# A change to a kernel

A Trainium2 kernel in Tile. Each change is traced through the code before it is run; then its result is given, and at the end why.

## The inputs

From the reference program:

~~~python
D_MODEL = 2048
BATCH = 1
SEQ = 256
DEPTH = 2
CHUNK = 64
N_MEM = 256
N_BRANCH = 4
BRANCH_WIDTH = D_MODEL // 4
HEAD_DIM = 128
N_HEADS = BRANCH_WIDTH // HEAD_DIM
IDX_HEADS = 8
IDX_DIM = 64
TOPK_MAX = 256
Q_BLOCK = 128
ROPE_BASE = 10000.0
EPS = 1e-6
W = BRANCH_WIDTH
SPLIT_SIZES = (W, W, W, W, IDX_HEADS * IDX_DIM, IDX_DIM, IDX_HEADS,
               W, W, W, W,
               W, W, W, W,
               W, W,
               N_BRANCH * D_MODEL)
IN_WIDTH = sum(SPLIT_SIZES)
kernel_name = 'hybrid_dsa_retnet_hgrn2_gated_block'
_drawn_inputs = setup_inputs
def setup_inputs(seed: int = 0) -> dict:
    key = jax.random.key(seed)
    ks = jax.random.split(key, 12)
    x = jax.random.normal(ks[0], (BATCH, SEQ, D_MODEL), jnp.float32)
    mem = jax.random.normal(ks[1], (BATCH, N_MEM, D_MODEL), jnp.float32)
    norm_g = 1.0 + 0.02 * jax.random.normal(ks[2], (DEPTH, D_MODEL), jnp.float32)
    w_in = jax.random.normal(ks[3], (DEPTH, D_MODEL, IN_WIDTH), jnp.float32) * D_MODEL ** -0.5
    qk_norm_g = 1.0 + 0.02 * jax.random.normal(ks[4], (DEPTH, 4, HEAD_DIM), jnp.float32)
    ret_norm_g = 1.0 + 0.02 * jax.random.normal(ks[5], (DEPTH, N_HEADS, HEAD_DIM), jnp.float32)
    hgrn_norm_g = 1.0 + 0.02 * jax.random.normal(ks[6], (DEPTH, N_HEADS, HEAD_DIM), jnp.float32)
    lb_logits = 0.5 * jax.random.normal(ks[7], (DEPTH, N_HEADS, HEAD_DIM), jnp.float32)
    w_mem_kv = jax.random.normal(ks[8], (DEPTH, D_MODEL, 2 * W), jnp.float32) * D_MODEL ** -0.5
    w_branch = jax.random.normal(ks[9], (DEPTH, N_BRANCH, W, D_MODEL), jnp.float32) * W ** -0.5
    w_out = jax.random.normal(ks[10], (DEPTH, D_MODEL, D_MODEL), jnp.float32) * D_MODEL ** -0.5
    return {'x': x, 'mem': mem, 'norm_g': norm_g, 'w_in': w_in, 'qk_norm_g': qk_norm_g,
            'ret_norm_g': ret_norm_g, 'hgrn_norm_g': hgrn_norm_g, 'lb_logits': lb_logits,
            'w_mem_kv': w_mem_kv, 'w_branch': w_branch, 'w_out': w_out}
def setup_inputs(seed=0):
    import zlib
    import numpy as np
    out = dict(_drawn_inputs(seed))
    spreads = {}
    factors = {'qk_norm_g': 8.0, 'ret_norm_g': 5.241, 'hgrn_norm_g': 5.611}
    for name, (base, spread) in spreads.items():
        noise = np.random.default_rng([zlib.crc32(name.encode()), seed]).standard_normal(out[name].shape)
        drawn = base * np.exp(spread * noise) if base else spread * noise
        out[name] = jnp.asarray(drawn.astype(out[name].dtype))
    for name, factor in factors.items():
        out[name] = (out[name] * factor).astype(out[name].dtype)
    return out
~~~

## The kernel

This version passes the check below.

~~~python
from collections import deque
from contextlib import ExitStack
import numpy as np
import concourse.bass as bass
import concourse.tile as tile
from concourse import mybir
from concourse._compat import with_exitstack
F32 = mybir.dt.float32
F32R = mybir.dt.float32r
U8 = mybir.dt.uint8
AF = mybir.ActivationFunctionType
OP = mybir.AluOpType
AX = mybir.AxisListType
DM, S, L, W, NH, HD, CH = 2048, 256, 2, 512, 4, 128, 64
NIH, NID, TOPK = 8, 64, 64
EPS = 1e-6
ISQ = HD ** -0.5
NEG, TAKEN, BETWEEN = -3.0e38, -3.3e38, -3.1e38
O_AQ, O_AK, O_AV, O_AZ, O_QI, O_KI = 0, 512, 1024, 1536, 2048, 2560
O_BQ, O_BK, O_BV, O_BZ = 2632, 3144, 3656, 4168
O_CF, O_CI, O_CQ, O_CZ = 4680, 5192, 5704, 6216
O_MQ, O_MZ, O_G = 6728, 7240, 7752
INW = O_G + 4 * DM
BR_ORDER = (2, 0, 3, 1)
CHUNKS = (
    [(O_CF, 512), (O_CQ, 512), (O_CI, 512), (O_CZ, 512)]
    + [(O_QI, 256), (O_QI + 256, 328), (O_AQ, 512), (O_AK, 512), (O_AV, 512), (O_AZ, 512)]
    + [(O_MQ, 512), (O_MZ, 512), (O_BQ, 512), (O_BK, 512), (O_BV, 512), (O_BZ, 512)]
    + [(O_G + n * DM + d * 512, 512) for d in range(4) for n in BR_ORDER]
)
CHUNK_AT, _o = {}, 0
for _c, _n in CHUNKS:
    CHUNK_AT[_c] = _o
    _o += DM * _n
assert _o == DM * INW
C_ID, C_D, C_COS, C_SIN, C_LEV = 0, 32, 32 + 1536, 32 + 1536 + 256, 32 + 1536 + 512
QUADS, FROM = (2, 8), (0, 1, 2, 0, 1, 0)
C_END = C_LEV + 16 + 48 * len(QUADS)
def shape_constants():
    c = np.zeros((128, C_END), np.float32)
    s = np.arange(128) % 32
    c[:, C_ID:C_ID + 32] = s[:, None] == np.arange(32)[None, :]
    log_g = np.log1p(-np.exp2(-5.0 - np.arange(NH)))
    t = np.arange(S)
    dist = np.abs(t[None, :] - t[:, None])
    seen = (t[:, None] // CH) <= (t[None, :] // CH)
    dec = np.where(seen[:, None, :], np.exp(log_g[None, :, None] * dist[:, None, :]), 0.0) * ISQ
    c[:, C_D:C_D + 1024] = dec[:128].reshape(128, 1024)
    c[:, C_D + 1024:C_D + 1536] = dec[128:, :, 128:].reshape(128, 512)
    inv = np.float32(10000.0) ** (-np.arange(0, HD, 2, dtype=np.float32) / np.float32(HD))
    ang = t.astype(np.float32)[:, None] * inv[None, :]
    cos, sin = np.cos(ang), np.sin(ang)
    for i in range(2):
        r = slice(128 * i, 128 * i + 128)
        c[:, C_COS + 128 * i:C_COS + 128 * i + 128] = np.concatenate([cos[r], cos[r]], 1)
        c[:, C_SIN + 128 * i:C_SIN + 128 * i + 128] = np.concatenate([-sin[r], sin[r]], 1)
    c[:, C_LEV:C_LEV + 16] = s[:, None] == 2 * np.arange(16)[None, :]
    for i, m in enumerate(QUADS):
        at, block = np.divmod(np.arange(48), 6 * m)
        start = 4 * m * at + m * np.array(FROM)[block // m]
        c[:, C_LEV + 16 + 48 * i:C_LEV + 64 + 48 * i] = (s[:, None] >= start) & (s[:, None] < start + m)
    return c
class Task:
    def __init__(self, steps):
        self.steps, self.done, self.value = steps, False, None
    def step(self):
        try:
            return next(self.steps) is not BLOCKED
        except StopIteration as e:
            self.done, self.value = True, e.value
            return True
BLOCKED = object()
MEM_ORDER = (
    ((0, 0), (1, 0), (0, 1), (1, 1), (0, 2), (0, 3), (1, 2), (1, 3)),
    ((0, 0), (0, 1), (0, 2), (0, 3), (1, 0), (1, 1), (1, 2), (1, 3)),
)
PAIR_ORDER = ((0, 0), (0, 1), (0, 2), (1, 0), (1, 1), (1, 2), (0, 3), (1, 3))
GEN, HL, RAW = 18, 4, 4
MOVES, STEPS, BANKS, WARM = 4, 2, 2, 9
class Stream:
    def __init__(self):
        self.loaded = self.cut = self.used = self.ticks = self.idle = self.banks = 0
        self.owed = self.due = self.sent = 0
        self.raw, self.parts, self.tasks, self.moves = deque(), deque(), [], deque()
    def add(self, steps):
        t = Task(steps)
        self.tasks.append(t)
        return t
    def rest(self, n):
        until = self.ticks + n
        while self.ticks < until:
            yield BLOCKED
    def bank(self):
        while self.banks == BANKS:
            yield BLOCKED
        self.banks += 1
    def free(self):
        self.banks -= 1
    def tick(self, part=1.0):
        self.ticks += part
        self.owed = min(self.owed + MOVES * part, MOVES)
        while self.owed >= 1 and self.moves:
            self.owed -= 1
            self.sent += 1
            self.moves.popleft()(self.sent)
    def pump(self, part):
        self.tick(part)
        self.due = min(self.due + STEPS * part, STEPS)
        for t in list(self.tasks):
            if self.due < 1:
                break
            self.due -= t.step()
            if t.done:
                self.tasks.remove(t)
    def finish(self, t):
        while not t.done:
            moved = t.step()
            if t.done:
                self.tasks.remove(t)
            elif not moved:
                ahead = self.tasks[:self.tasks.index(t)]
                if not any(u.step() for u in ahead):
                    self.tick()
                    self.idle += 1
                    assert self.idle < 1000
                self.tasks = [u for u in self.tasks if not u.done]
        return t.value
def gemm_plan(wmem, win, wbr, wout):
    p = []
    def add(src, off, n, nb=4):
        p.extend((src, off + b * 512 * n, n) for b in range(nb))
    for l in range(L):
        p.extend((wmem, (2 * l + i) * DM * 512 + b * 512 * 512, 512) for i, b in MEM_ORDER[l])
    def pair(*at):
        p.extend((src, off + b * 512 * 512, 512) for (src, off), b in ((at[i], b) for i, b in PAIR_ORDER))
    for l in range(L):
        pair(*((win, l * DM * INW + CHUNK_AT[c]) for c in (O_CF, O_CQ)))
        for c, n in CHUNKS[2:16]:
            add(win, l * DM * INW + CHUNK_AT[c], n)
        for d in range(4):
            for n in BR_ORDER:
                add(win, l * DM * INW + CHUNK_AT[O_G + n * DM + d * 512], 512)
                add(wbr, ((l * 4 + n) * 4 + d) * W * 512, 512, 1)
        pair(*((wout, (l * 4 + c) * DM * 512) for c in range(2)))
        for c in range(2, 4):
            add(wout, (l * 4 + c) * DM * 512, 512)
    return p
def wait_for(box, key):
    while key not in box:
        yield BLOCKED
    return box[key]
@with_exitstack
def trunk(ctx: ExitStack, tc: tile.TileContext, x, xt, memt, ng, qkg, hg, lbl, win, wmem, wbr, wout,
          cf, out):
    nc = tc.nc
    te, ve, ac, po, sy = nc.tensor, nc.vector, nc.scalar, nc.gpsimd, nc.sync
    cst = ctx.enter_context(tc.tile_pool(name="cst", bufs=1))
    wpool = ctx.enter_context(tc.tile_pool(name="wpool", bufs=HL))
    gen = ctx.enter_context(tc.tile_pool(name="gen", bufs=GEN))
    xtp = ctx.enter_context(tc.tile_pool(name="xtp", bufs=8))
    sml = ctx.enter_context(tc.tile_pool(name="sml", bufs=24))
    psg = ctx.enter_context(tc.tile_pool(name="psg", bufs=2, space=bass.MemoryType.PSUM))
    psb = ctx.enter_context(tc.tile_pool(name="psb", bufs=2, space=bass.MemoryType.PSUM))
    def G(shape, name, dt=F32):
        return gen.tile(shape, dt, tag="g", name=name)
    def SM(n, name):
        return sml.tile([128, n], F32, tag="s", name=name)
    def PB(name):
        return psb.tile([128, 1024], F32, tag="pb", name=name)
    def dram(t, off, pitch, n):
        return bass.AP(tensor=t.tensor, offset=t.offset + off, ap=[[pitch, 128], [1, n]])
    xs = cst.tile([128, 2, DM], F32, name="xs")
    csb = cst.tile([128, C_END], F32, name="csb")
    msb = cst.tile([128, C_END - C_LEV], U8, name="msb")
    ones = cst.tile([128, 32], F32, name="ones")
    ngs = cst.tile([128, L, 16], F32, name="ngs")
    qks = cst.tile([128, L, 4], F32, name="qks")
    hgs = cst.tile([128, 2, W], F32, name="hgs")
    lbs = cst.tile([128, L, NH], F32, name="lbs")
    nhalf = cst.tile([128, 1], F32, name="nhalf")
    ident = csb[:, C_ID:C_ID + 32]
    ve.memset(nhalf, -0.5)
    ve.memset(ones, 1.0)
    plan = gemm_plan(wmem, win, wbr, wout)
    stream = Stream()
    def load(fine=False):
        src, off, n = plan[stream.loaded]
        raw = wpool.tile([128, 4, n], F32, tag="raw", name="raw", bufs=RAW)
        stream.loaded += 1
        stream.raw.append((raw, n))
        def part(a, b):
            sy.dma_start(raw[:, a:b, :].rearrange("p k n -> p (k n)"), dram(src, off + a * n, 4 * n, (b - a) * n))
        if fine:
            return part
        part(0, 4)
    def split_weights(fine=False, then=None):
        raw, n = stream.raw[0]
        j = stream.cut % 2
        hi = wpool.tile([128, 2, n], F32R, tag="hi", name="whi")
        lo = wpool.tile([128, 2, n], F32R, tag="lo", name="wlo")
        for a, b in [(0, 1), (1, 2)] if fine else [(0, 2)]:
            r = raw[:, 2 * j + a:2 * j + b, :]
            ac.copy(hi[:, a:b, :], r)
            ve.tensor_sub(lo[:, a:b, :], r, hi[:, a:b, :].bitcast(F32))
            if then and a == 0:
                then()
        stream.parts.append((hi, lo))
        stream.cut += 1
        if j:
            stream.raw.popleft()
            if stream.loaded < len(plan):
                load()
    def gemms(lhs, outs, n, names, tail=False, order=None, then=None):
        tiles = [psg.tile([128, 2, 512], F32, tag="pg", name=name) for name in names]
        nb = len(lhs)
        for o, b in order or [(o, b) for o in range(len(outs)) for b in range(nb)]:
            if isinstance(lhs[b], Task):
                lhs[b] = stream.finish(lhs[b])
            ah, al = lhs[b]
            ps, (src, off) = tiles[o], outs[o]
            assert plan[stream.used // 2] == (src, off + b * 512 * n, n)
            for j in range(2):
                wh, wl = stream.parts.popleft()
                steps = [(k, t) for k in range(2) for t in range(2)]
                if tail and b == nb - 1 and j:
                    steps.sort(key=lambda kt: kt[1])
                for k, t in steps:
                    c = slice(t * 128, t * 128 + 128)
                    first, last = b == 0 and j == 0 and k == 0, b == nb - 1 and j == 1 and k == 1
                    te.matmul(ps[:, t, :n], ah[:, 2 * j + k, c], wh[:, k, :], start=first, stop=False)
                    te.matmul(ps[:, t, :n], ah[:, 2 * j + k, c], wl[:, k, :], start=False, stop=False)
                    te.matmul(ps[:, t, :n], al[:, 2 * j + k, c], wh[:, k, :], start=False, stop=last)
                stream.used += 1
                stream.pump(n / 512)
                if stream.cut < 2 * len(plan):
                    split_weights()
            if then and b == nb - 1:
                then[o](ps)
        return tiles
    def gemm(lhs, src, off, n, name, tail=False):
        return gemms(lhs, [(src, off)], n, [name], tail)[0]
    def split(src, pool, tag, name):
        hi = pool.tile([128, 4, 256], F32R, tag=tag, name=name + "h")
        lo = pool.tile([128, 4, 256], F32R, tag=tag, name=name + "l")
        ac.copy(hi, src)
        ve.tensor_sub(lo, src, hi.bitcast(F32))
        return hi, lo
    def split_scaled(src, g, pool, tag, name):
        hi = pool.tile([128, 4, 256], F32R, tag=tag, name=name + "h")
        lo = pool.tile([128, 4, 256], F32R, tag=tag, name=name + "l")
        for k in range(4):
            ac.activation(hi[:, k, :], src[:, k, :], AF.Copy, scale=g[:, k:k + 1])
            ve.scalar_tensor_tensor(lo[:, k, :], src[:, k, :], g[:, k:k + 1], hi.bitcast(F32)[:, k, :],
                                    op0=OP.mult, op1=OP.subtract)
        return hi, lo
    def rsq(ss, n, scale, name):
        v = SM(n, name + "v")
        ve.tensor_scalar(v, ss, scale, EPS, op0=OP.mult, op1=OP.add)
        r = SM(n, name + "r")
        po.tensor_tensor(r, v, nhalf.to_broadcast([128, n]), op=OP.pow)
        return r
    def fold(cuts, nb, name):
        inner = G([128, nb, 128], name + "i")
        at = 0
        for shape, src in cuts:
            n = int(np.prod(shape))
            part = inner[:, at:at + n, :]
            if len(shape) == 2:
                part = part.rearrange("p (a b) c -> p a b c", a=shape[0])
            ve.transpose(part, src)
            at += n
        yield from stream.rest(1)
        whole = G([128, nb, 128], name)
        def move(q, a, b):
            q.dma_start(whole[b, :, a], inner[a, :, b])
        cut = [slice(32 * i, 32 * i + 32) for i in range(4)]
        left = [(a, b) for a in cut for b in cut]
        def moved(i):
            move((po, sy)[i % 2], *left.pop())
        stream.moves.extend([moved] * 16)
        while left:
            yield BLOCKED
        yield from stream.rest(3)
        return whole
    def transposed(src, name):
        u = yield from fold([((4, 2), src.rearrange("p t (h c) -> p h t c", h=4))], 8, name)
        return u.rearrange("p (h t) c -> p h (t c)", h=4)
    def evac(ps, rs, name, n=512):
        u = G([128, 2, n], name)
        for t in range(2):
            if rs is None:
                ac.copy(u[:, t, :], ps[:, t, :n])
            else:
                ac.activation(u[:, t, :], ps[:, t, :n], AF.Copy, scale=rs[:, t:t + 1])
        return u
    def bc(a, n):
        return a[:, :, None].to_broadcast([128, a.shape[1], n])
    def normed_t(ps, rs, g, name):
        u = evac(ps, rs, name + "u")
        def turn():
            sq = G([128, 2, 512], name + "sq")
            ac.activation(sq, u, AF.Square)
            yield
            ss = SM(8, name + "ss")
            ve.reduce_sum(ss, sq.rearrange("p t (h d) -> p (t h) d", h=4), axis=AX.X)
            r = rsq(ss, 8, 1.0 / HD, name)
            yield
            qn = u.rearrange("p t (h d) -> p (t h) d", h=4)
            ve.tensor_mul(qn, qn, bc(r, HD))
            yield
            pt = yield from transposed(u, name + "pt")
            ac.activation(pt, pt, AF.Copy, scale=g)
            return pt
        return turn()
    def gate_path(ps, rs, name):
        sg = G([128, 2, 512], name + "sg")
        zs = G([128, 2, 512], name + "zs")
        for t in range(2):
            ac.activation(sg[:, t, :], ps[:, t, :], AF.Sigmoid, scale=rs[:, t:t + 1])
            ve.scalar_tensor_tensor(zs[:, t, :], ps[:, t, :], rs[:, t:t + 1], sg[:, t, :],
                                    op0=OP.mult, op1=OP.mult)
        return zs
    def branch_t(y, name):
        u = yield from transposed(y, name + "pt")
        return split(u, gen, "g", name)
    def head_norm(ps, zs, g, name):
        v = ps.rearrange("p (a d) -> p a d", a=8)
        zg = G([128, 2, 512], name + "zg")
        ve.tensor_tensor(zg, zs, g[:, None, :].to_broadcast([128, 2, W]), op=OP.mult)
        sq = G([128, 8, 128], name + "sq")
        ac.activation(sq, v, AF.Square)
        yield
        ss = SM(8, name + "ss")
        ve.reduce_sum(ss, sq, axis=AX.X)
        r = rsq(ss, 8, 1.0 / HD, name)
        yield
        y1 = G([128, 8, 128], name + "y1")
        ve.tensor_mul(y1, v, bc(r, HD))
        stream.free()
        y = G([128, 2, 512], name + "y")
        ve.tensor_tensor(y, y1.rearrange("p (t h) d -> p t (h d)", t=2), zg, op=OP.mult)
        yield
        return (yield from branch_t(y, name))
    def attend(box, names, keys, name):
        qt = yield from wait_for(box, names[0])
        kt = yield from wait_for(box, names[1])
        masks = None
        if names[4] is not None:
            masks = yield from wait_for(box, names[4])
        y = G([128, 2, 512], name + "y")
        for t in range(2):
            nk = keys[t]
            nb = nk // 128
            yield from stream.bank()
            lg = PB(f"{name}lg{t}")[:, :4 * nk].rearrange("p (h s) -> p h s", h=4)
            for h in range(4):
                te.matmul(lg[:, h, :], qt[:, h, t * 128:t * 128 + 128], kt[:, h, :nk], start=True, stop=True)
            yield
            if masks is not None:
                lm = G([128, 4, nk], f"{name}lm{t}")
                ve.tensor_add(lm, lg, masks[t][:, None, :].to_broadcast([128, 4, nk]))
                lg = lm
                stream.free()
            mx = SM(4, f"{name}mx{t}")
            ve.reduce_max(mx, lg, axis=AX.X)
            nm = SM(4, f"{name}nm{t}")
            ve.tensor_scalar(nm, mx, -ISQ, None, op0=OP.mult)
            yield
            p = G([128, 4, nk], f"{name}p{t}")
            sm = SM(4, f"{name}sm{t}")
            for h in range(4):
                ac.activation(p[:, h, :], lg[:, h, :], AF.Exp, bias=nm[:, h:h + 1], scale=ISQ,
                              accum_out=sm[:, h:h + 1])
            if masks is None:
                stream.free()
            yield
            rc = SM(4, f"{name}rc{t}")
            ve.reciprocal(rc, sm)
            pt = yield from fold([((4 * nb,), p.rearrange("p h (b s) -> p (h b) s", b=nb))], 4 * nb, f"{name}pT{t}")
            pt = pt.rearrange("p (h b) s -> p h (b s)", h=4)
            v = yield from wait_for(box, names[2])
            yield
            yield from stream.bank()
            ov = PB(f"{name}ov{t}")[:, :512].rearrange("p (h d) -> p h d", h=4)
            for h in range(4):
                for b in range(nb):
                    te.matmul(ov[:, h, :], pt[:, h, b * 128:b * 128 + 128], v[:, b, h * 128:h * 128 + 128],
                              start=b == 0, stop=b == nb - 1)
            yield
            on = G([128, 4, 128], f"{name}on{t}")
            ve.tensor_mul(on, ov, bc(rc, HD))
            stream.free()
            zs = yield from wait_for(box, names[3])
            ve.tensor_tensor(y[:, t, :], on.rearrange("p h d -> p (h d)"), zs[:, t, :], op=OP.mult)
            yield
        yield
        return (yield from branch_t(y, name))
    def selection(qi0, qi1, name):
        wv = SM(16, name + "w").rearrange("p (t h) -> p t h", t=2)
        ve.tensor_scalar(wv, qi1[:, :, 320:328], NIH ** -0.5, None, op0=OP.mult)
        kk = G([128, 2, 2, 64], name + "kk")
        ac.copy(kk, qi1[:, :, None, 256:320].to_broadcast([128, 2, 2, 64]))
        yield
        kit = yield from fold([((2,), kk.rearrange("p t a d -> p t (a d)"))], 2, name + "kt")
        kit = kit.rearrange("p t s -> p (t s)")
        qit = yield from fold([((2, 2), u[:, :, :256].rearrange("p t (b c) -> p b t c", b=2)) for u in (qi0, qi1)],
                              8, name + "qt")
        qit = qit.rearrange("p (b t) s -> p b (t s)", b=4)
        masks = []
        for t in range(2):
            nk = 128 * (t + 1)
            per = 1024 // nk
            sc = G([128, nk], f"{name}sc{t}")
            for g in range(8 // per):
                yield
                yield from stream.bank()
                ps = PB(f"{name}rp{t}{g}").rearrange("p (h s) -> p h s", h=per)
                for h in range(g * per, g * per + per):
                    j = (h % 2) * (per // 2) + (h % per) // 2
                    q = slice((h % 2) * 64, (h % 2) * 64 + 64)
                    te.matmul(ps[:, j, :], qit[q, h // 2, t * 128:t * 128 + 128], kit[q, :nk],
                              start=True, stop=True)
                rl = G([128, per, nk], f"{name}rl{t}{g}")
                ac.activation(rl, ps, AF.Relu, scale=NID ** -0.5)
                stream.free()
                for h in range(g * per, g * per + per):
                    j = (h % 2) * (per // 2) + (h % per) // 2
                    if h == 0:
                        ve.tensor_scalar(sc, rl[:, j, :], wv[:, t, h:h + 1], None, op0=OP.mult)
                    else:
                        ve.scalar_tensor_tensor(sc, rl[:, j, :], wv[:, t, h:h + 1], sc, op0=OP.mult, op1=OP.add)
            ve.memset(sc[0:64, nk - 64:nk], NEG)
            m8 = [SM(8, f"{name}m8{t}{i}") for i in range(2)]
            for i in range(TOPK // 8):
                yield
                ve.max(m8[i % 2], sc)
                ve.match_replace(sc, m8[i % 2], sc, TAKEN)
            mk = G([128, nk], f"{name}mk{t}")
            ve.tensor_scalar(mk, sc, BETWEEN, -1.0e30, op0=OP.is_gt, op1=OP.mult)
            masks.append(mk)
        return masks
    def rope_t(ps, rs, name):
        a = G([128, 2, 512], name + "a")
        b = G([128, 2, 512], name + "b")
        for t in range(2):
            pv = ps[:, t, :].rearrange("p (h d) -> p h d", h=4)
            av = a[:, t, :].rearrange("p (h d) -> p h d", h=4)
            bv = b[:, t, :].rearrange("p (h d) -> p h d", h=4)
            ct = csb[:, C_COS + 128 * t:C_COS + 128 * t + 128][:, None, :].to_broadcast([128, 4, 128])
            st = csb[:, C_SIN + 128 * t:C_SIN + 128 * t + 128][:, None, :].to_broadcast([128, 4, 128])
            ve.scalar_tensor_tensor(av, pv, rs[:, t:t + 1], ct, op0=OP.mult, op1=OP.mult)
            for lo, hi in ((0, 64), (64, 0)):
                ve.scalar_tensor_tensor(bv[:, :, lo:lo + 64], pv[:, :, hi:hi + 64], rs[:, t:t + 1],
                                        st[:, :, lo:lo + 64], op0=OP.mult, op1=OP.mult)
        ve.tensor_tensor(a, a, b, op=OP.add)
        def turn():
            yield
            return (yield from transposed(a, name + "pt"))
        return turn()
    def mix_values(blocks, v, name):
        ps = PB(name + "o").rearrange("p (t h d) -> p t h d", t=2, h=4)
        a00, a01, a11 = blocks
        for h in range(4):
            d = slice(h * 128, h * 128 + 128)
            te.matmul(ps[:, 0, h, :], a00(h), v[:, 0, d], start=True, stop=True)
        for h in range(4):
            d = slice(h * 128, h * 128 + 128)
            te.matmul(ps[:, 1, h, :], a01(h), v[:, 0, d], start=True, stop=False)
            te.matmul(ps[:, 1, h, :], a11(h), v[:, 1, d], start=False, stop=True)
        return ps.rearrange("p t h d -> p (t h d)")
    def retention_scores(qt, kt, name):
        yield from stream.bank()
        p0 = PB(name + "s0").rearrange("p (h t) -> p h t", h=4)
        for h in range(4):
            te.matmul(p0[:, h, :], kt[:, h, 0:128], qt[:, h, :], start=True, stop=True)
        s0 = G([128, 4, 256], name + "s0s")
        ve.tensor_mul(s0, p0, csb[:, C_D:C_D + 1024].rearrange("p (h t) -> p h t", h=4))
        stream.free()
        yield
        yield from stream.bank()
        p1 = PB(name + "s1")[:, :512].rearrange("p (h t) -> p h t", h=4)
        for h in range(4):
            te.matmul(p1[:, h, :], kt[:, h, 128:256], qt[:, h, 128:256], start=True, stop=True)
        s1 = G([128, 4, 128], name + "s1s")
        ve.tensor_mul(s1, p1, csb[:, C_D + 1024:C_D + 1536].rearrange("p (h t) -> p h t", h=4))
        stream.free()
        return (lambda h: s0[:, h, 0:128]), (lambda h: s0[:, h, 128:256]), (lambda h: s1[:, h, :])
    def hgrn_scores(uf, uq, lb, olb, name):
        f = yield from transposed(uf, name + "f")
        ac.activation(f, f, AF.Sigmoid)
        for h in range(4):
            ve.tensor_scalar(f[:, h, :], f[:, h, :], olb[:, h:h + 1], lb[:, h:h + 1], op0=OP.mult, op1=OP.add)
        yield
        kd = G([128, 4, 256], name + "k")
        ve.tensor_scalar(kd, f, -1.0, 1.0, op0=OP.mult, op1=OP.add)
        q0 = yield from transposed(uq, name + "q0")
        qd = G([128, 4, 256], name + "q")
        ve.tensor_mul(qd, q0, f)
        yield
        kf, qf = (u.rearrange("p h t -> p (h t)") for u in (kd, qd))
        tot = f.rearrange("p h t -> p (h t)")
        def decayed(m, tot):
            nb = 512 // m
            tv = tot.rearrange("p (b two) -> p b two", two=2)
            qv = qf.rearrange("p (b two j) -> p b two j", two=2, j=m)
            kv = kf.rearrange("p (b two j) -> p b two j", two=2, j=m)
            ve.tensor_mul(qv[:, :, 1, :], qv[:, :, 1, :], tv[:, :, 0:1].to_broadcast([128, nb, m]))
            ve.tensor_mul(kv[:, :, 0, :], kv[:, :, 0, :], tv[:, :, 1:2].to_broadcast([128, nb, m]))
            if m == 64:
                return None
            nt = G([128, nb], f"{name}T{m}")
            ve.tensor_mul(nt, tv[:, :, 0], tv[:, :, 1])
            return nt
        strips = [slice(32 * i, 32 * i + 32) for i in range(4)]
        def eight(mask, *shape):
            return mask[:, None].to_broadcast([128, 8, *shape])
        own = G([128, 1024], name + "own")
        ve.tensor_mul(own, q0.rearrange("p h t -> p (h t)"), kf)
        yield
        near = G([128, 512], name + "near")
        ve.tensor_mul(near, qf.rearrange("p (b two) -> p b two", two=2)[:, :, 1],
                      kf.rearrange("p (b two) -> p b two", two=2)[:, :, 0])
        a = G([128, 8, 128], name + "A")
        po.memset(a, 0.0)
        yield from stream.rest(2)
        yield from stream.bank()
        ps = PB(name + "dg")
        for i, st in enumerate(strips):
            te.matmul(ps[st, 0:256].rearrange("p (g t) -> p g t", g=8), ones,
                      own.rearrange("p (g i t) -> p g i t", g=8, i=4)[:, :, i, :], start=True, stop=True)
        for i, st in enumerate(strips):
            te.matmul(ps[st, 512:640].rearrange("p (g t) -> p g t", g=8), ones,
                      near.rearrange("p (g i t) -> p g i t", g=8, i=4)[:, :, i, :], start=True, stop=True)
        in32 = G([128, 8, 32], name + "in")
        ve.tensor_mul(in32, ps[:, 0:256].rearrange("p (g t) -> p g t", g=8), eight(ident, 32))
        ve.copy_predicated(in32.rearrange("p g (b two) -> p g b two", two=2)[:, :, :, 1], eight(msb[:, 0:16], 16),
                           ps[:, 512:640].rearrange("p (g b) -> p g b", g=8))
        stream.free()
        yield
        tot = decayed(1, tot)
        for i, m in enumerate(QUADS):
            n = 8 // m
            yield
            mask = msb[:, 16 + 48 * i:64 + 48 * i].rearrange("p (n x) -> p n x", n=n)
            vs = []
            for half in range(2):
                qv = qf[:, 512 * half:512 * half + 512].rearrange("p (n b j) -> p n b j", b=4, j=m)
                dv = tot.rearrange("p (h n b) -> p h n b", h=2, b=4)[:, half]
                vt = G([128, 16 * n, 6, m], f"{name}V{half}")
                ac.copy(vt[:, :, 0:3, :], qv[:, :, 1:4, :])
                ve.tensor_mul(vt[:, :, 3:5, :], qv[:, :, 2:4, :],
                              dv[:, :, 1:3, None].to_broadcast([128, 16 * n, 2, m]))
                ve.tensor_mul(vt[:, :, 5, :], vt[:, :, 4, :], dv[:, :, 1:2].to_broadcast([128, 16 * n, m]))
                vs.append(vt.rearrange("p (g n) b j -> p g (n b j)", g=4))
            yield from stream.rest(2)
            yield from stream.bank()
            ps = PB(f"{name}l{i}")[:, :384].rearrange("p (g c) -> p g c", g=8)
            for g in range(8):
                for i, st in enumerate(strips):
                    te.matmul(ps[st, g, :], kd[:, g // 2, (g % 2) * 128 + 32 * i:(g % 2) * 128 + 32 * i + 32],
                              vs[g // 4][:, g % 4, 48 * i:48 * i + 48], start=True, stop=True)
            pv = ps.rearrange("p g (n x) -> p g n x", n=n)
            av = in32.rearrange("p g (n x) -> p g n x", n=n)
            for t0, at, w in ((1, 0, 3), (2, 3, 2), (3, 5, 1)):
                ve.copy_predicated(av[:, :, :, t0 * m:], eight(mask[:, :, at * m:(at + w) * m], n, w * m),
                                   pv[:, :, :, at * m:(at + w) * m])
            stream.free()
            yield
            tot = decayed(m, tot)
            yield
            tot = decayed(2 * m, tot)
        yield
        for st in strips:
            ve.tensor_copy(a[st, :, st], in32[st])
        vs = []
        for half in range(2):
            qv = qf[:, 512 * half:512 * half + 512].rearrange("p (n b j) -> p n b j", b=4, j=32)
            dv = tot.rearrange("p (h n b) -> p h n b", h=2, b=4)[:, half]
            vt = G([128, 4, 6, 32], f"{name}V{half}")
            ac.copy(vt[:, :, 0:4:3, :], qv[:, :, 1:3, :])
            ac.copy(vt[:, :, 5, :], qv[:, :, 3, :])
            ve.tensor_mul(vt[:, :, 1:5:3, :], qv[:, :, 2:4, :], dv[:, :, 1:3, None].to_broadcast([128, 4, 2, 32]))
            ve.tensor_mul(vt[:, :, 2, :], vt[:, :, 4, :], dv[:, :, 1:2].to_broadcast([128, 4, 32]))
            vs.append(vt.rearrange("p g b j -> p g (b j)"))
        yield from stream.rest(2)
        yield from stream.bank()
        ps = PB(name + "l2").rearrange("p (g t) -> p g t", g=8)
        for g in range(8):
            for i, (c, w) in enumerate(((0, 96), (96, 64), (160, 32))):
                te.matmul(ps[strips[i], g, 128 - w:], kd[:, g // 2, (g % 2) * 128 + 32 * i:(g % 2) * 128 + 32 * i + 32],
                          vs[g // 4][:, g % 4, c:c + w], start=True, stop=True)
        for i, w in enumerate((96, 64, 32)):
            ac.copy(a[strips[i], :, 128 - w:], ps[strips[i], :, 128 - w:])
        stream.free()
        yield
        tot = decayed(32, tot)
        yield
        decayed(64, tot)
        yield from stream.rest(3)
        yield from stream.bank()
        ps = PB(name + "x")[:, :512].rearrange("p (h t) -> p h t", h=4)
        for h in range(4):
            te.matmul(ps[:, h, :], kd[:, h, 0:128], qd[:, h, 128:256], start=True, stop=True)
        ax = G([128, 4, 128], name + "AX")
        ac.copy(ax, ps)
        stream.free()
        return (lambda h: a[:, 2 * h, :]), (lambda h: ax[:, h, :]), (lambda h: a[:, 2 * h + 1, :])
    def split_pieces(hi, lo, raw, cuts):
        for k0, k1 in cuts:
            ac.copy(hi[:, k0:k1, :], raw[:, k0:k1, :])
            ve.tensor_sub(lo[:, k0:k1, :], raw[:, k0:k1, :], hi[:, k0:k1, :].bitcast(F32))
    def split_later(raw, after, name):
        yield from stream.rest(after)
        return split(raw, gen, "g", name)
    warm = G([128, 128], "warm")
    ve.memset(warm, 0.0)
    heat = PB("heat")
    for i in range(WARM):
        te.matmul(heat[:, :128], warm, warm, start=True, stop=True)
    memr = [G([128, 4, 256], "memr") for b in range(4)]
    ac.dma_start(memr[0][:, 0:1, :], memt[:, 0:1, :])
    for i in range(2):
        part = load(True)
        for k in range(4):
            part(k, k + 1)
            if i == 0 and k in (1, 2):
                sy.dma_start(memr[0][:, k:2 * k, :], memt[:, k:2 * k, :])
    sy.dma_start(memr[1], memt[:, 4:8, :])
    load()
    load()
    for b in (2, 3):
        sy.dma_start(memr[b], memt[:, 4 * b:4 * b + 4, :])
    hi = G([128, 4, 256], "memh", F32R)
    lo = G([128, 4, 256], "meml", F32R)
    ve.tensor_copy(hi[:, 0:1, :], memr[0][:, 0:1, :])
    def rest_of_pair():
        ve.tensor_sub(lo[:, 0:1, :], memr[0][:, 0:1, :], hi[:, 0:1, :].bitcast(F32))
        split_pieces(hi, lo, memr[0], [(1, 2)])
    split_weights(True, rest_of_pair)
    split_pieces(hi, lo, memr[0], [(2, 4)])
    for i in range(3):
        split_weights(True)
    memx = [(hi, lo)] + [stream.add(split_later(memr[b], 3 * b - 2, "mem")) for b in range(1, 4)]
    box = {}
    def keep(key, steps):
        box[key] = yield from steps
    def first_constants():
        yield from stream.rest(1)
        sy.dma_start(ngs, ng)
        sy.dma_start(csb[:, :C_D], cf[:, :C_D])
        yield from stream.rest(2)
        sy.dma_start(qks, qkg)
        sy.dma_start(lbs, lbl)
    def first_turned(b):
        yield from stream.rest(3 + 4 * b)
        raw = G([128, 4, 256], "xr")
        sy.dma_start(raw, xt[:, 4 * b:4 * b + 4, :])
        yield from stream.rest(7)
        return split_scaled(raw, ngs[:, 0, 4 * b:4 * b + 4], xtp, "xt", f"x0{b}")
    ssq0 = SM(8, "ssq0")
    def first_squares(c):
        yield from stream.rest(19 + 2 * c)
        sy.dma_start(xs[:, :, c * 512:c * 512 + 512], x[:, :, c * 512:c * 512 + 512])
        yield from stream.rest(7)
        for t in range(2):
            sq = G([128, 512], "xsq")
            ac.activation(sq, xs[:, t, c * 512:c * 512 + 512], AF.Square,
                          accum_out=ssq0[:, t * 4 + c:t * 4 + c + 1])
    def last_constants():
        yield from stream.rest(27)
        sy.dma_start(csb[:, C_D:], cf[:, C_D:])
        yield from stream.rest(7)
        po.tensor_copy(msb, csb[:, C_LEV:C_END])
        lower_bounds()
    lbv = cst.tile([128, L, NH], F32, name="lbv")
    olb = cst.tile([128, L, NH], F32, name="olb")
    def lower_bounds():
        mx, e, sm = SM(4, "lbm"), SM(8, "lbe").rearrange("p (l h) -> p l h", l=2), SM(4, "lbsum")
        ve.tensor_max(mx, lbs[:, 0, :], lbs[:, 1, :])
        for l in range(L):
            ve.tensor_sub(e[:, l, :], lbs[:, l, :], mx)
        ac.activation(e, e, AF.Exp)
        ve.tensor_add(sm, e[:, 0, :], e[:, 1, :])
        ve.reciprocal(sm, sm)
        for l in range(L):
            ve.tensor_mul(e[:, l, :], e[:, l, :], sm)
        ve.tensor_sub(lbv[:, 0, :], e[:, 0, :], e[:, 0, :])
        ve.tensor_add(sm, e[:, 0, :], e[:, 1, :])
        ve.tensor_sub(lbv[:, 1, :], sm, e[:, 0, :])
        ve.tensor_scalar(olb, lbv, -1.0, 1.0, op0=OP.mult, op1=OP.add)
    def rms(ssq, l):
        s2 = SM(2, f"ss{l}")
        ve.reduce_sum(s2, ssq.rearrange("p (t c) -> p t c", t=2), axis=AX.X)
        return rsq(s2, 2, 1.0 / DM, f"rs{l}")
    def scale_of(ssq, ready, l):
        while not all(t.done for t in ready):
            yield BLOCKED
        return rms(ssq, l)
    stream.add(first_constants())
    xh = [stream.add(first_turned(b)) for b in range(4)]
    rs = stream.add(scale_of(ssq0, [stream.add(first_squares(c)) for c in range(4)], 0))
    stream.add(last_constants())
    for l in range(L):
        def keys_of(ps, l=l):
            stream.add(keep(f"mk{l}", normed_t(ps, None, qks[:, l, 3:4], f"mk{l}")))
        def values_of(ps, l=l):
            box[f"mv{l}"] = evac(ps, None, f"mv{l}")
        gemms(memx, [(wmem, (2 * l + i) * DM * 512) for i in range(2)], 512, ["mk", "mv"], order=MEM_ORDER[l],
              then=[keys_of, values_of])
    for l in range(L):
        sy.dma_start(hgs.rearrange("p a b -> p (a b)"), hg[l].partition_broadcast(128))
        def proj(c0, n=512, name="u"):
            return gemm(xh, win, l * DM * INW + CHUNK_AT[c0], n, name)
        def key(n, l=l):
            return f"{n}{l}"
        def mixed(scores, v, z, g, name):
            sc = yield from wait_for(box, key(scores))
            vt = yield from wait_for(box, key(v))
            zs = yield from wait_for(box, key(z))
            yield
            yield from stream.bank()
            return (yield from head_norm(mix_values(sc, vt, name), zs, g, name + "n"))
        def retain():
            q = yield from wait_for(box, key("bq"))
            k = yield from wait_for(box, key("bk"))
            return (yield from retention_scores(q, k, "b"))
        br = {}
        early = []
        def scaled(name, l=l):
            def take(ps):
                if isinstance(early[0], Task):
                    early[0] = stream.finish(early[0])
                early.append(evac(ps, early[0], name))
            return take
        early.append(rs)
        gemms(xh, [(win, l * DM * INW + CHUNK_AT[c]) for c in (O_CF, O_CQ)], 512, ["u", "u"], order=PAIR_ORDER,
              then=[scaled("uf"), scaled("uq")])
        rs, uf, uq = early
        stream.add(keep(key("cs"), hgrn_scores(uf, uq, lbv[:, l, :], olb[:, l, :], "c")))
        br[2] = stream.add(mixed("cs", "ci", "cz", hgs[:, 1, :], "c"))
        box[key("ci")] = evac(proj(O_CI), rs, "ci")
        box[key("cz")] = gate_path(proj(O_CZ), rs, "cz")
        qi0 = evac(proj(O_QI, 256), rs, "qi0", 256)
        qi1 = evac(proj(O_QI + 256, 328), rs, "qi1", 328)
        stream.add(keep(key("ix"), selection(qi0, qi1, "ix")))
        stream.add(keep(key("aq"), normed_t(proj(O_AQ), rs, qks[:, l, 0:1], "aq")))
        stream.add(keep(key("ak"), normed_t(proj(O_AK), rs, qks[:, l, 1:2], "ak")))
        br[0] = stream.add(attend(box, [key(n) for n in ("aq", "ak", "av", "az", "ix")], (128, 256), "a"))
        box[key("av")] = evac(proj(O_AV), rs, "av")
        box[key("az")] = gate_path(proj(O_AZ), rs, "az")
        stream.add(keep(key("mq"), normed_t(proj(O_MQ), rs, qks[:, l, 2:3], "mq")))
        br[3] = stream.add(attend(box, [key("mq"), f"mk{l}", f"mv{l}", key("mz"), None], (256, 256), "m"))
        box[key("mz")] = gate_path(proj(O_MZ), rs, "mz")
        stream.add(keep(key("bq"), rope_t(proj(O_BQ), rs, "bq")))
        stream.add(keep(key("bk"), rope_t(proj(O_BK), rs, "bk")))
        stream.add(keep(key("bs"), retain()))
        br[1] = stream.add(mixed("bs", "bv", "bz", hgs[:, 0, :], "b"))
        box[key("bv")] = evac(proj(O_BV), rs, "bv")
        box[key("bz")] = gate_path(proj(O_BZ), rs, "bz")
        def merged(acc, d):
            u = yield from transposed(acc, "mgp")
            return split(u, gen, "g", f"mg{d}")
        mg = []
        for d in range(4):
            acc = G([128, 2, 512], f"acc{d}")
            for i, n in enumerate(BR_ORDER):
                pg = proj(O_G + n * DM + d * 512)
                gt = G([128, 2, 512], "gate")
                for t in range(2):
                    ac.activation(gt[:, t, :], pg[:, t, :], AF.Sigmoid, scale=rs[:, t:t + 1])
                if isinstance(br[n], Task):
                    br[n] = stream.finish(br[n])
                pb = gemm([br[n]], wbr, ((l * 4 + n) * 4 + d) * W * 512, 512, "bw")
                if i == 0:
                    ve.tensor_mul(acc, pb, gt)
                else:
                    ve.tensor_mul(gt, pb, gt)
                    ve.tensor_tensor(acc, acc, gt, op=OP.add)
            mg.append(stream.add(merged(acc, d)))
        def turned(c, xc, nssq, l=l):
            u = yield from transposed(xc, "xp")
            r = split_scaled(u, ngs[:, l + 1, 4 * c:4 * c + 4], xtp, "xt", f"x1{c}")
            for t in range(2):
                sq = G([128, 512], "xsq")
                ac.activation(sq, xc[:, t, :], AF.Square, accum_out=nssq[:, t * 4 + c:t * 4 + c + 1])
            return r
        if l + 1 < L:
            nssq = SM(8, "ssq1")
        nx = []
        def added(c, l=l):
            def take(ps):
                for t in range(2):
                    xc = xs[:, t, c * 512:c * 512 + 512]
                    ve.tensor_add(xc, ps[:, t, :], xc)
                    if l == L - 1:
                        sy.dma_start(out[:, t, c * 512:c * 512 + 512], xc)
                if l + 1 < L:
                    nx.append(stream.add(turned(c, xs[:, :, c * 512:c * 512 + 512], nssq)))
            return take
        wo = [(wout, (l * 4 + c) * DM * 512) for c in range(4)]
        gemms(mg, wo[:2], 512, ["wo", "wo"], order=PAIR_ORDER, then=[added(0), added(1)])
        for c in (2, 3):
            added(c)(gemm(mg, *wo[c], 512, "wo", tail=l == L - 1 and c == 3))
        if l + 1 < L:
            xh, rs = nx, stream.add(scale_of(nssq, list(nx), 1))
def _cols(w, chunks):
    parts = [w[:, c:c + n].reshape(-1, 4, 128, n).transpose(0, 2, 1, 3).reshape(-1) for c, n in chunks]
    return np.concatenate(parts)
def _layout(inputs):
    a = {k: np.asarray(v) for k, v in inputs.items()}
    flat = [(c, 512) for c in range(0, DM, 512)]
    x = a["x"][0]
    r = {
        "x": x.reshape(2, 128, DM).transpose(1, 0, 2),
        "xt": x.T.reshape(16, 128, S).transpose(1, 0, 2),
        "memt": a["mem"][0].T.reshape(16, 128, S).transpose(1, 0, 2),
        "ng": a["norm_g"].reshape(L, 16, 128).transpose(2, 0, 1),
        "qkg": a["qk_norm_g"].transpose(2, 0, 1),
        "hg": np.stack([a["ret_norm_g"].reshape(L, W), a["hgrn_norm_g"].reshape(L, W)], 1).reshape(L, 2 * W),
        "lbl": a["lb_logits"].transpose(2, 0, 1),
        "win": np.concatenate([_cols(a["w_in"][l], CHUNKS) for l in range(L)]),
        "wmem": np.concatenate([_cols(a["w_mem_kv"][l], flat[:2]) for l in range(L)]),
        "wbr": np.concatenate([_cols(a["w_branch"][l, n], flat) for l in range(L) for n in range(4)]),
        "wout": np.concatenate([_cols(a["w_out"][l], flat) for l in range(L)]),
    }
    r["cf"] = shape_constants()
    return {k: np.ascontiguousarray(v) for k, v in r.items()}
def kernel(**inputs):
    import concourse.bacc as bacc
    from concourse.bass_utils import run_bass_kernel_spmd
    nc = bacc.Bacc("TRN2", target_bir_lowering=False, num_devices=1)
    arrays, args = {}, []
    for name, v in _layout(inputs).items():
        arrays[f"in_{name}"] = v
        args.append(nc.dram_tensor(f"in_{name}", v.shape, mybir.dt.from_np(v.dtype), kind="ExternalInput").ap())
    args.append(nc.dram_tensor("out_0", (128, 2, DM), F32, kind="ExternalOutput").ap())
    with tile.TileContext(nc, schedule_with_timeline_sim=True) as tc:
        with tc.manual_schedule(engines=None):
            trunk(tc, *args)
    r = run_bass_kernel_spmd(nc, [arrays], core_ids=[0])
    got = r.results[0]["out_0"]
    return np.ascontiguousarray(got.transpose(1, 0, 2)).reshape(1, S, DM)
~~~

## The check

Each version is built for the chip and then run in the instruction-level simulator with its race detector on. The run must end, and the outputs must be finite and agree with the reference within bounds. A version can fail by a data race, a semaphore race, a deadlock, NaN or inf, wrong values, a read of memory that it has not written, or a refusal by the build. The simulator fills memory that was never written with NaN and refuses most reads of bytes that still belong to an earlier tile. Tile gives a tile its slot at its first write; tiles of one tag take their slots in the order in which the code first writes them, while other ready work may be reordered; a deadlock over slots is found when the kernel is built.

## Change 1, to the kernel above

~~~diff
--- before.py
+++ after.py
@@ -295,6 +295,16 @@
         return u
     def bc(a, n):
         return a[:, :, None].to_broadcast([128, a.shape[1], n])
+    def halved(src, name):
+        n = src.shape[2]
+        hi, lo = G([128, 4, n], name + "hi", F32R), G([128, 4, n], name + "lo", F32R)
+        ac.copy(hi, src)
+        yield
+        ve.tensor_sub(lo, src, hi.bitcast(F32))
+        return hi, lo
+    def triple(out, w, x):
+        for i, (a, b) in enumerate(((0, 0), (0, 1), (1, 0))):
+            te.matmul(out, w[a], x[b], start=i == 0, stop=i == 2)
     def normed_t(ps, rs, g, name):
         u = evac(ps, rs, name + "u")
         def turn():
@@ -348,13 +358,22 @@
         if names[4] is not None:
             masks = yield from wait_for(box, names[4])
         y = G([128, 2, 512], name + "y")
+        ks = None
         for t in range(2):
             nk = keys[t]
             nb = nk // 128
+            if nk == 256:
+                qs = yield from halved(qt[:, :, t * 128:t * 128 + 128], f"{name}q{t}")
+                if ks is None:
+                    ks = yield from halved(kt, name + "k")
+                yield
             yield from stream.bank()
             lg = PB(f"{name}lg{t}")[:, :4 * nk].rearrange("p (h s) -> p h s", h=4)
             for h in range(4):
-                te.matmul(lg[:, h, :], qt[:, h, t * 128:t * 128 + 128], kt[:, h, :nk], start=True, stop=True)
+                if nk == 256:
+                    triple(lg[:, h, :], [u[:, h, :] for u in qs], [u[:, h, :] for u in ks])
+                else:
+                    te.matmul(lg[:, h, :], qt[:, h, t * 128:t * 128 + 128], kt[:, h, :nk], start=True, stop=True)
             yield
             if masks is not None:
                 lm = G([128, 4, nk], f"{name}lm{t}")
@@ -469,10 +488,13 @@
             te.matmul(ps[:, 1, h, :], a11(h), v[:, 1, d], start=False, stop=True)
         return ps.rearrange("p t h d -> p (t h d)")
     def retention_scores(qt, kt, name):
+        ks = yield from halved(kt[:, :, 0:128], name + "k")
+        qs = yield from halved(qt, name + "q")
+        yield
         yield from stream.bank()
         p0 = PB(name + "s0").rearrange("p (h t) -> p h t", h=4)
         for h in range(4):
-            te.matmul(p0[:, h, :], kt[:, h, 0:128], qt[:, h, :], start=True, stop=True)
+            triple(p0[:, h, :], [u[:, h, :] for u in ks], [u[:, h, :] for u in qs])
         s0 = G([128, 4, 256], name + "s0s")
         ve.tensor_mul(s0, p0, csb[:, C_D:C_D + 1024].rearrange("p (h t) -> p h t", h=4))
         stream.free()
~~~

### Trace

1. The diff, in order.
   - `halved`: two new F32R tiles of tag "g" with shape [128,4,n], `hi` on ScalarE and `lo` on VectorE, with a yield between.
   - `triple`: three matmuls into one PSUM slice.
   - `attend`: when `nk == 256`, splits a 128-column slice of `qt` every t and `kt` once, adds yields before `stream.bank()`, and uses `triple` for the logits.
   - `retention_scores`: splits `kt[:, :, 0:128]` and all of `qt` before its first bank, and uses `triple` for `p0`. `p1` stays fp32.
   - No pool, bufs or PSUM tile is changed.

2. Shapes. `qt` and `kt` come from `transposed`, as `p h (t c)`, so both are [128,4,256]. `src.shape[2]` is 128 for the query slice and 256 for `kt`. In `attend` the stationary operand is [128,128], the moving one [128,256], and `lg[:, h, :]` is [128,256]. In retention the stationary operand is the 128-column `ks` and the moving one the 256-column `qs`, filling `p0[:, h, :]` of 256. Everything matches.

3. Operand rules. `hi` and `lo` are SBUF tiles written by engines that produce F32R for `split` in the same form, and both operands of each new matmul are F32R. No PSUM operand goes to GpSimd, and `tensor_sub` takes two SBUF inputs, both starting at partition 0. Legal.

4. Do two accumulation groups collide in one bank? `lg` and `p0` are 1024 fp32, two banks; heads 0 and 1 share the first, 2 and 3 the second. The Trainium skill says that a `start` matmul clears the written bits of the whole bank in the quadrants it writes, and that TensorE writes land in issue order. For h=0 the three matmuls carry start T,F,F and stop F,F,T, and only then does h=1 start. Head 0's data stays, and nothing accumulates onto it again. Heads 2 and 3 repeat this. Closed by the loop nesting: `triple` is complete per head.

5. Which products are formed? Pairs (0,0),(0,1),(1,0) give hi·hi, hi·lo, lo·hi. For the `a` branch `w` is `qs` and `x` is `ks`; for retention `w` is `ks` and `x` is `qs`, in the order of the lines replaced. The dropped lo·lo is second order, as in the three matmuls of `gemms`. With gains of 8 the logits are large, but the remaining error is a small fraction near that of the projections feeding them. The values hold.

6. Is anything read before it is written? In `attend`, `ks = None` precedes the t loop. For keys (128,256), t=0 takes the plain branch and t=1 makes both `qs` and `ks`. For (256,256), t=0 makes `ks` and t=1 reuses it with a fresh `qs`. `hi` is written before the yield and `lo` after; the matmuls come after both returns. The comprehension's `u` is local. Every byte read is written under its own name.

7. Can the yields upset the PSUM bank count? `halved` finishes before `stream.bank()` in both places, so no bank is held during the new work. `finish` counts a plain yield as progress, so the idle assertion is not approached.

8. Do the 18 slots of tag "g" still suffice? Each slot is 4 KiB and even the half-size tiles take one. A rough timeline of layer 0, with four moves and two steps per tick and a fold of about 8 ticks: projections end at AQ 49, AK 57, AV 65, AZ 73, MQ 81, MZ 89, BQ 97, BK 105, BV 113, BZ 121. HGRN scores finish near 56, the `c` split near 68.

9. The `a` branch at t=1, near tick 83. Live: memory keys and values of both layers 4, `c` halves 2, `aq`, `ak`, one mask, `av`, `az`, `y`: 12. `qs` adds 2, after which `aq` is dead: 13. `ks` adds 2: 15, then `ak` dies. The `mq` turn beside it adds its `u` and `sq`, or fold inner and whole: about 17. `lm` is written after the logits, when `qs` and `ks` have had their last read. It fits.

10. The `m` branch at t=0, near 96. Live, among others: `mk1`, `mv1`, `mv0`, `mk0` 4, `c` 2, `mz`, `mq`. `qs` and `ks` bring 4 more, the rope tiles `a` and `b` of `bq` 2 more. At t=1, near 108: `mk1`, `mv1`, `mv0` 3, `ks` 2, `c` 2, `a` halves 2, `y`, `mz`, `mq`, `bq`: 13, the `bk` fold 15, `qs` 17. `mk0` died at the split of `kt`, so keeping `ks` costs one slot net across the loop.

11. Retention, near 114, which adds four tiles while `kt` and `qt` both remain for `p1`. Live: `mk1`, `mv1`, `mv0` 3, `c` 2, `a` halves 2, `m` `y` and `mz` 2, the pT1 fold's inner and whole 2, `bq`, `bk`, `bv`: 14. `ks` 2 and `qs` 2 bring 18. The fold's inner dies at its last move, about tick 115, while the last `lo` is written about then. `s0` comes after the `p0` matmuls, the last readers of all four new tiles. The count reaches 18 at worst and does not exceed it; the timeline is approximate to a tile or so. `bz`'s two tiles come at 121, after those four are gone. In layer 1 `mk0` and `mv0` are gone, so it is looser.

12. Ordering. All new tiles are pool tiles, so Tile generates the waits: ScalarE copy to VectorE subtract, both to TensorE, and release after the last reader. The new reads of `qt` and `kt` follow the folds' DMAs by the same tracking. No hand-written semaphore is involved.

13. Weighing. Arithmetic, PSUM groups and shapes close with lines. The riskiest new access is the first write of the last retention `qs` tile against 18 slots. By step 11's count it closes, since the 14 tiles live before the four splits make 18 with them, though with almost no spare slot. The forecast is a pass, with a slot deadlock at build as the remaining danger.

Verdict before the run: it passes the check (chance of passing: 69 in 100).

### Result

The version passed the check. It also gave the right result on a Trainium2 chip.

## Why change 1 passed

A near version deadlocked:

~~~text
DeadlockException: Deadlock detected!
Tile azzs_2755 (needed by I-2757, InstTensorScalarPtr from kernel.py::337) is waiting for a slot of tag 'g' of pool 'gen' (bufs=18); all of that tag's slots are held by akhi_2725, aklo_2726, akpt_2469, aqhi_2492, aqlo_2493, aqpt_2227, av_2549, azsg_2754, cnh_2615, cnl_2616, ixmk0_2643, ixsc1_2645, mk0hi_671, mk0lo_672, mk1hi_974, mk1lo_975, mv0_496, mv1_858.
Tile raw_2797 (needed by I-2798, InstDMACopy from kernel.py::192) is waiting for a slot of tag 'raw' (without tag= or offset=, a tile's tag is its name) of pool 'wpool' (bufs=4); all of that tag's slots are held by raw_2597, raw_2650, raw_2709, raw_2752.
[cut]
~~~

From that version to this one (the hunks that bear on the fault; 4 others are left out):

~~~diff
--- before.py
+++ after.py
@@ -296,23 +296,15 @@
     def bc(a, n):
         return a[:, :, None].to_broadcast([128, a.shape[1], n])
-    def halved(pt, name, g, whole, parts):
-        hi = G([128, 4, parts.stop - parts.start], name + "hi", F32R)
-        lo = G([128, 4, parts.stop - parts.start], name + "lo", F32R)
-        if g is None:
-            ac.copy(hi, pt[:, :, parts])
-        else:
-            ac.activation(hi, pt[:, :, parts], AF.Copy, scale=g)
-        yield
-        if g is None:
-            ve.tensor_sub(lo, pt[:, :, parts], hi.bitcast(F32))
-            return pt, hi, lo
-        ve.scalar_tensor_tensor(lo, pt[:, :, parts], g, hi.bitcast(F32), op0=OP.mult, op1=OP.subtract)
-        if whole is not None:
-            ac.activation(pt[:, :, whole], pt[:, :, whole], AF.Copy, scale=g)
-        return pt, hi, lo
+    def halved(src, name):
+        n = src.shape[2]
+        hi, lo = G([128, 4, n], name + "hi", F32R), G([128, 4, n], name + "lo", F32R)
+        ac.copy(hi, src)
+        yield
+        ve.tensor_sub(lo, src, hi.bitcast(F32))
+        return hi, lo
     def triple(out, w, x):
         for i, (a, b) in enumerate(((0, 0), (0, 1), (1, 0))):
             te.matmul(out, w[a], x[b], start=i == 0, stop=i == 2)
-    def normed_t(ps, rs, g, name, *cuts):
+    def normed_t(ps, rs, g, name):
         u = evac(ps, rs, name + "u")
         def turn():
@@ -328,5 +320,6 @@
             yield
             pt = yield from transposed(u, name + "pt")
-            return (yield from halved(pt, name, g, *cuts))
+            ac.activation(pt, pt, AF.Copy, scale=g)
+            return pt
         return turn()
     def gate_path(ps, rs, name):
@@ -366,16 +359,20 @@
             masks = yield from wait_for(box, names[4])
         y = G([128, 2, 512], name + "y")
+        ks = None
         for t in range(2):
             nk = keys[t]
             nb = nk // 128
+            if nk == 256:
+                qs = yield from halved(qt[:, :, t * 128:t * 128 + 128], f"{name}q{t}")
+                if ks is None:
+                    ks = yield from halved(kt, name + "k")
+                yield
             yield from stream.bank()
             lg = PB(f"{name}lg{t}")[:, :4 * nk].rearrange("p (h s) -> p h s", h=4)
             for h in range(4):
-                if nk == 128:
-                    te.matmul(lg[:, h, :], qt[0][:, h, t * 128:t * 128 + 128], kt[0][:, h, :nk], start=True, stop=True)
+                if nk == 256:
+                    triple(lg[:, h, :], [u[:, h, :] for u in qs], [u[:, h, :] for u in ks])
                 else:
-                    c = t * 128 + 128 - S
-                    c = slice(c + qt[1].shape[2] - 128, c + qt[1].shape[2])
-                    triple(lg[:, h, :], [u[:, h, c] for u in qt[1:]], [u[:, h, :] for u in kt[1:]])
+                    te.matmul(lg[:, h, :], qt[:, h, t * 128:t * 128 + 128], kt[:, h, :nk], start=True, stop=True)
             yield
             if masks is not None:
@@ -726,5 +725,5 @@
     for l in range(L):
         def keys_of(ps, l=l):
-            stream.add(keep(f"mk{l}", normed_t(ps, None, qks[:, l, 3:4], f"mk{l}", None, slice(0, 256))))
+            stream.add(keep(f"mk{l}", normed_t(ps, None, qks[:, l, 3:4], f"mk{l}")))
         def values_of(ps, l=l):
             box[f"mv{l}"] = evac(ps, None, f"mv{l}")
@@ -767,14 +766,14 @@
         qi1 = evac(proj(O_QI + 256, 328), rs, "qi1", 328)
         stream.add(keep(key("ix"), selection(qi0, qi1, "ix")))
-        stream.add(keep(key("aq"), normed_t(proj(O_AQ), rs, qks[:, l, 0:1], "aq", slice(0, 128), slice(128, 256))))
-        stream.add(keep(key("ak"), normed_t(proj(O_AK), rs, qks[:, l, 1:2], "ak", slice(0, 128), slice(0, 256))))
+        stream.add(keep(key("aq"), normed_t(proj(O_AQ), rs, qks[:, l, 0:1], "aq")))
+        stream.add(keep(key("ak"), normed_t(proj(O_AK), rs, qks[:, l, 1:2], "ak")))
         br[0] = stream.add(attend(box, [key(n) for n in ("aq", "ak", "av", "az", "ix")], (128, 256), "a"))
         box[key("av")] = evac(proj(O_AV), rs, "av")
         box[key("az")] = gate_path(proj(O_AZ), rs, "az")
-        stream.add(keep(key("mq"), normed_t(proj(O_MQ), rs, qks[:, l, 2:3], "mq", None, slice(0, 256))))
+        stream.add(keep(key("mq"), normed_t(proj(O_MQ), rs, qks[:, l, 2:3], "mq")))
         br[3] = stream.add(attend(box, [key("mq"), f"mk{l}", f"mv{l}", key("mz"), None], (256, 256), "m"))
         box[key("mz")] = gate_path(proj(O_MZ), rs, "mz")
-        stream.add(keep(key("bq"), rope_t(proj(O_BQ), rs, "bq", 256)))
-        stream.add(keep(key("bk"), rope_t(proj(O_BK), rs, "bk", 128)))
+        stream.add(keep(key("bq"), rope_t(proj(O_BQ), rs, "bq")))
+        stream.add(keep(key("bk"), rope_t(proj(O_BK), rs, "bk")))
         stream.add(keep(key("bs"), retain()))
         br[1] = stream.add(mixed("bs", "bv", "bz", hgs[:, 0, :], "b"))
~~~

The place most likely to break was the 18 slots of tag "g". Each `halved` call takes two of them, and a tile gets its slot at its first write, so what matters is how long the split pairs live. Here they are made inside the consumer: `qs = yield from halved(qt[:, :, t * 128:t * 128 + 128], f"{name}q{t}")` and `ks = yield from halved(kt, name + "k")` stand just ahead of `yield from stream.bank()` and the logits. The query pair dies with its own `triple` matmuls, the key pair with the last t that uses it, and `qt` or `kt` is released once its last reader has run. Retention splits likewise just before `p0`.

The near version split in the producers: `normed_t` ended in `return (yield from halved(pt, name, g, *cuts))`. Its message lists `mk0hi_671, mk0lo_672, mk1hi_974, mk1lo_975` holding slots while `azzs_2755` waits, beside `akhi_2725`, `aklo_2726`, `aqhi_2492`, `aqlo_2493` and the whole `akpt_2469`, `aqpt_2227`. Both memory keys thus cost two slots each rather than one, from their split until their attention, and the `aq` and `ak` triples six rather than two. All 18 were held, and the weight tile `raw_2797` waited as well. The rule (a slot is held until the tile's last access, which for these tiles is the last reader) is Tile's release; the message itself shows only which tiles held the slots.

The trace in hindsight. Steps 8 to 11 decided it: they found the slot count to be the risk and set the short life of the pairs against it. The timelines in those steps, with "near tick 83" and "The count reaches 18 at worst", are estimates from a hand schedule; no printed run gives the passing version's occupancy, so the exact peak stays unmeasured. The pass settles that the build found no slot deadlock and that the values agree with the reference; the chip run was right too. Step 5's "near that of the projections" was a guess, which the pass bears out within the check's bounds.

To carry over. When a change splits an operand into extra tiles of a shared tag, count the slots held from each tile's first write to its last access, and check whether the split stands at the producer or just before the consumer.
